# A change to a kernel

A Trainium2 kernel in Tile. Each change is traced through the code before it is run; then its result is given, and at the end why.

## The inputs

From the reference program:

~~~python
D_MODEL = 1024
BATCH = 1
SEQ = 2048
DEPTH = 1
D_MIX = 2 * D_MODEL
D_MLSTM = D_MIX // 2
NH_MLSTM = 8
DH_MLSTM = D_MLSTM // NH_MLSTM
MLSTM_CHUNK = 128
D_LRU = D_MIX - D_MLSTM
NB_LRU = 8
BS_LRU = D_LRU // NB_LRU
LRU_C = 8.0
CONV_W = 4
N_EXPERTS = 32
N_GROUPS = 8
EXPERTS_PER_GROUP = N_EXPERTS // N_GROUPS
TOP_K = 2
D_FF = D_MODEL // 2
MOE_BLOCK = 128
DEEPNORM_ALPHA = (2 * DEPTH) ** 0.25
DEEPNORM_BETA = (8 * DEPTH) ** -0.25
LN_EPS = 1e-5
N_IN = 4 * D_MLSTM + 2 * NH_MLSTM + 2 * D_LRU
IN_SPLITS = (2 * D_MLSTM, 3 * D_MLSTM, 4 * D_MLSTM, 4 * D_MLSTM + NH_MLSTM,
             4 * D_MLSTM + 2 * NH_MLSTM, 4 * D_MLSTM + 2 * NH_MLSTM + D_LRU)
kernel_name = "hymba_mlstm_rglru_deepnorm_grouped_moe"
~~~

The reference program's inputs, by name, type and shape:

~~~text
x: float32 [1, 2048, 1024]
c: float32 [1, 1024]
w_ada: float32 [1, 1024, 6144]
b_ada: float32 [1, 6144]
w_in: float32 [1, 1024, 6160]
b_in: float32 [1, 6160]
w_conv_m: float32 [1, 4, 2048]
b_conv_m: float32 [1, 2048]
mh_norm_g: float32 [1, 1024]
w_conv_r: float32 [1, 4, 1024]
b_conv_r: float32 [1, 1024]
w_a: float32 [1, 8, 128, 128]
b_a: float32 [1, 1024]
w_x: float32 [1, 8, 128, 128]
b_x: float32 [1, 1024]
lru_lambda: float32 [1, 1024]
lru_norm_g: float32 [1, 1024]
w_out: float32 [1, 2048, 1024]
w_router: float32 [1024, 32]
b_router: float32 [32]
w_gate: float32 [1, 32, 1024, 512]
w_up: float32 [1, 32, 1024, 512]
w_down: float32 [1, 32, 512, 1024]
ln_g: float32 [1, 2, 1024]
ln_b: float32 [1, 2, 1024]
~~~

## The kernel

This version passes the check below. Parts that the changes do not touch are left out, as marked.

~~~python
import math
import concourse.bass as bass
import concourse.tile as tile
from concourse import mybir
from concourse.masks import make_identity
F32 = mybir.dt.float32
F32R = mybir.dt.float32r
I32 = mybir.dt.int32
AF = mybir.ActivationFunctionType
ALU = mybir.AluOpType
PSUM = bass.MemoryType.PSUM
DRAM = bass.MemoryType.DRAM
P = 128
D = 1024
S = 2048
KD = D // P
NT = S // P
CH = 512
NCHUNK = S // CH
JC = CH // P
NH = 8
EPS = 1e-5
ALPHA = 2.0 ** 0.25
NE = 32
DFF = 512
BIG = 1e30
GC0 = math.sqrt(2.0 / math.pi)
GC1 = GC0 * 0.044715
# ... lines 29 to 34 stand in the diff
    mask = cn["mask"]
    tri = cn["tri"]
    ones = cn["ones"]
    expm = cn["mhalf"]
    tiny = cn["tiny"]
    w_in = A["w_in"][0]
    import contextlib
    es = contextlib.ExitStack()
    with es:
        kp = es.enter_context(tc.tile_pool(name="kp", bufs=1))
        sp = es.enter_context(tc.tile_pool(name="sp", bufs=4))
        xp = es.enter_context(tc.tile_pool(name="xp", bufs=4))
        ps = es.enter_context(tc.tile_pool(name="ps", bufs=1, space=PSUM))
        start = tc.tile_pool(name="start", bufs=1)
        stp = start.__enter__()
        def mm(*a, **k):
            tc.keep_in_program_order(nc.tensor.matmul(*a, **k))
        def tpose(o, i, idn=ident):
            tc.keep_in_program_order(nc.tensor.transpose(o, i, idn))
        def X(shape=(P, D)):
            return xp.tile(list(shape), F32, tag="x", name="x")
        def T(tag, bufs=1, shape=(P, CH), dt=F32):
            return tp.tile(list(shape), dt, tag=tag, name=tag, bufs=bufs)
        def pacc():
            return ps.tile([P, CH], F32, tag="acc", name="acc", bufs=3)
        def ptr():
            return ps.tile([P, CH], F32, tag="tr", name="tr", bufs=2)
        stA = stp.tile([P, P], F32, name="stA")
        nc.sync.dma_start(stA[96:104], A["c"].rearrange("o (k p) -> (o k) p", p=P))
        nc.sync.dma_start(stA[0:64], A["w_conv_m"][0].rearrange("k (n p) -> k n p", p=P))
        nc.sync.dma_start(stA[64:96], A["w_conv_r"][0].rearrange("k (n p) -> k n p", p=P))
        nc.sync.dma_start(stA[104:120], A["b_ada"][0, 0:2 * D].rearrange("(n p) -> n p", p=P))
        nc.sync.dma_start(stA[120:128], A["lru_lambda"][0].rearrange("(n p) -> n p", p=P))
        zt = {}
        def load_x(c):
            zt[c] = []
            for j in range(JC):
                x = X()
                r0 = c * CH + j * P
                nc.sync.dma_start(x, A["x"][0, r0:r0 + P, :])
                zt[c].append(x)
        def norm_x(c):
            for x in zt[c]:
# ... lines 78 to 80 left out
                mv = sp.tile([P, 2], F32, tag="mv", name="mv")
                nc.vector.bn_aggr(mv, st.rearrange("p a b -> p (a b)"))
                rs = sp.tile([P, 1], F32, tag="rs", name="rs")
                nc.vector.tensor_scalar(rs, mv[:, 1:2], EPS, None, ALU.add)
                nc.gpsimd.tensor_tensor(rs, rs, expm[:, 0:1], ALU.pow)
                nc.vector.tensor_scalar(x, x, mv[:, 0:1], rs, ALU.subtract, ALU.mult)
        load_x(0)
        wa_t = []
        for k in range(KD):
            wa = stp.tile([P, 2 * D], F32, tag="wa", name="wa", bufs=4)
            nc.sync.dma_start(wa, A["w_ada"][0, k * P:(k + 1) * P, 0:2 * D])
            wa_t.append(wa)
        stB = stp.tile([P, P], F32, name="stB")
        nc.gpsimd.memset(stB, 0.0)
        for lo, n, src in ((0, 32, A["b_in"][0, 0:4096]), (32, 16, A["b_in"][0, 4112:6160]),
                           (48, 16, A["b_conv_m"][0]), (64, 8, A["b_conv_r"][0]),
                           (72, 8, A["b_a"][0]), (80, 8, A["b_x"][0]),
                           (88, 8, A["mh_norm_g"][0]), (96, 8, A["lru_norm_g"][0])):
            nc.sync.dma_start(stB[lo:lo + n], src.rearrange("(n p) -> n p", p=P))
        colA = kp.tile([P, P], F32, name="colA")
        colB = kp.tile([P, P], F32, name="colB")
        for st, col in ((stA, colA), (stB, colB)):
            t = ptr()
            tpose(t[:, :P], st, ident)
            nc.vector.tensor_copy(col, t[:, :P])
        norm_x(0)
        cc = kp.tile([P, KD], F32, name="cc")
# ... lines 108 to 135 left out
        nc.vector.tensor_scalar(cn["gcol"][:, 0:8], colB[:, 88:96], 0.5, None, ALU.mult)
        nc.vector.tensor_copy(cn["gcol"][:, 8:16], colB[:, 96:104])
# ... lines 138 to 169 left out
        for i in range(2):
            v_ = kp.tile([P, JC, 130], F32, name=f"vaug{i}")
            nc.gpsimd.memset(v_[:, :, 128:130], 1.0)
            vaug.append(v_)
        decb = kp.tile([P, 2, NH, JC], F32, name="decb")
        colsC = [kp.tile([P, JC, 24], F32, name=f"colsC{i}") for i in range(2)]
        gcar = kp.tile([NH, 1], F32, name="gcar")
        nc.gpsimd.memset(gcar, 0.0)
        bif = kp.tile([40, 1], F32, name="bif")
        nc.gpsimd.memset(bif, 0.0)
        stk = kp.tile([40, CH], F32, name="stk")
        nc.gpsimd.memset(stk, 0.0)
        wif = stp.tile([P, KD * 40], F32, name="wif").rearrange("p (k n) -> p k n", n=40)
# ... lines 183 to 185 left out
        nc.sync.dma_start(bif[0:8], A["b_in"][0, 4096:4104].rearrange("(h o) -> h o", o=1))
        nc.sync.dma_start(bif[32:40], A["b_in"][0, 4104:4112].rearrange("(h o) -> h o", o=1))
        ifh = kp.tile([P, KD, 40], F32R, name="ifh")
        ifl = kp.tile([P, KD, 40], F32R, name="ifl")
        nc.scalar.activation(ifh, wif, AF.Copy)
        nc.vector.tensor_sub(ifl, wif, ifh.bitcast(F32))
        start.__exit__(None, None, None)
        tp = es.enter_context(tc.tile_pool(name="tp", bufs=1))
        rp = es.enter_context(tc.tile_pool(name="rp", bufs=2))
        wp = es.enter_context(tc.tile_pool(name="wp", bufs=5))
        up = es.enter_context(tc.tile_pool(name="up", bufs=2))
        uT = {}
        def emit_uT(c):
            uh = up.tile([P, KD, CH], F32R, tag="uh", name="uh")
            ul = up.tile([P, KD, CH], F32R, tag="ul", name="ul")
            uT[c] = (uh, ul)
            return [lambda ks=ks: emit_uT_k(c, ks) for ks in ((0, 1), (2, 3), (4, 5), (6, 7))]
        def emit_uT_k(c, ks):
            uh, ul = uT[c]
            for k in ks:
                t = ptr()
                for j in range(JC):
                    tpose(t[:, j * P:(j + 1) * P], zt[c][j][:, k * P:(k + 1) * P])
                u = T("th" if k % 2 else "y", 1 if k % 2 else 2)
                nc.scalar.activation(uh[:, k, :], t, AF.Identity, scale=sc1[:, k:k + 1], bias=sh1[:, k:k + 1])
                nc.scalar.activation(u, t, AF.Identity, scale=sc1[:, k:k + 1], bias=sh1[:, k:k + 1])
                nc.vector.tensor_sub(ul[:, k, :], u, uh[:, k, :].bitcast(F32))
        seq = []
        for half in range(2):
            for h in range(NH):
                for base in (4112, 5136, 0, 1024, 2048, 3072):
                    seq.append(base + h * P)
        wq = {}
        wstate = {"next": 0, "free": 5}
        def load_w(most=99):
            while wstate["free"] > 0 and wstate["next"] < min(len(seq), most):
                i = wstate["next"]
                col = seq[i]
                raw = rp.tile([P, KD, P], F32, tag="raw", name="raw")
                nc.sync.dma_start(raw, w_in[:, col:col + P].rearrange("(k p) n -> p k n", p=P))
                wh = wp.tile([P, KD, P], F32R, tag="wh", name="wh")
                wl = wp.tile([P, KD, P], F32R, tag="wl", name="wl")
                nc.scalar.activation(wh, raw, AF.Copy)
                nc.vector.tensor_sub(wl, raw, wh.bitcast(F32))
                wq[i] = (wh, wl)
                wstate["next"] += 1
                wstate["free"] -= 1
        def proj(wh, wl, c, m=P):
            uh, ul = uT[c]
            p = pacc()
            n = 0
            for k in range(KD):
                for a, b in ((wh, ul), (wh, uh), (wl, uh)):
# ... lines 239 to 253 stand in the diff
            nc.scalar.activation(ift, p[0:40], AF.Identity, bias=bif)
            cc_ = colsC[c % 2]
            r = {}
            def g1():
                t = ptr()[:, :JC * 40].rearrange("p (j n) -> p j n", n=40)
                for j in range(JC):
                    tpose(t[:, j, :], ift[:, j * P:(j + 1) * P], ident[:40, :40])
                r["i"] = t[:, :, 0:8]
                f = sp.tile([P, JC, NH], F32, tag="gf", name="gf", bufs=1)
# ... lines 263 to 265 left out
                nc.vector.scalar_tensor_tensor(f, f, 0.0, z, ALU.min, ALU.subtract)
                r["lf"] = f
            def g2():
                pb = ptr()[:, 480:480 + JC * NH].rearrange("p (j n) -> p j n", n=NH)
                mm(pb, tri, r["lf"], start=True, stop=True)
# ... lines 271 to 275 left out
            def g3():
                t = ptr()
                for j in range(JC):
                    tpose(t[0:40, j * P:(j + 1) * P], r["ab"][:, j, :])
                a, b, g = T("l1", 1)[0:NH], T("l2", 1)[0:NH], T("l3", 1)[0:NH]
                nc.scalar.activation(a, t[0:8], AF.Copy)
                nc.scalar.activation(b, t[32:40], AF.Copy)
                mp = sp.tile([NH, JC], F32, tag="mp", name="mp")
                nc.vector.tensor_copy(mp[:, 0:1], gcar)
                for j in range(JC):
                    js = slice(j * P, (j + 1) * P)
                    e_ = (j + 1) * P
                    nc.vector.tensor_tensor_scan(g[:, js], ones[0:NH], a[:, js], mp[:, j:j + 1], ALU.mult, ALU.max)
                    nxt = mp[:, j + 1:j + 2] if j < JC - 1 else gcar
                    nc.vector.tensor_add(nxt, g[:, e_ - 1:e_], b[:, e_ - 1:e_])
                g3_ = g.rearrange("h (j t) -> h j t", t=P)
                nc.sync.dma_start(rows_dram[0, :, c * CH:(c + 1) * CH], g)
# ... lines 293 to 295 left out
                nc.sync.dma_start(rows_dram[1, :, c * CH:(c + 1) * CH], wi)
                dc = sp.tile([NH, JC], F32, tag="dc", name="dc")
                nc.vector.tensor_sub(dc, mp, g[:, P - 1:CH:P])
                nc.scalar.activation(dc, dc, AF.Exp)
                nc.sync.dma_start(dec_dram[c], dc)
                nc.sync.dma_start(decb[:, c % 2], dec_dram[c:c + 1].to_broadcast([P, NH, JC]))
# ... lines 302 to 305 left out
                nc.scalar.activation(stk[32:40], b, AF.Exp, scale=-1.0)
            def g4():
                t = ptr()[:, :JC * 40].rearrange("p (j n) -> p j n", n=40)
                for j in range(JC):
                    tpose(t[:, j, :], stk[:, j * P:(j + 1) * P], ident[:40, :40])
                nc.vector.tensor_copy(cc_[:, :, 8:16], t[:, :, 0:8])
                nc.vector.tensor_scalar(cc_[:, :, 16:24], t[:, :, 32:40], SQRT_DH, None, ALU.mult)
            at(1, g1)
            at(2, g2)
            at(3, g3)
            at(5, g4)
            end_slot()
        def conv(x, w0, w1, w2, w3, bias, tag):
            y = T(tag, 2)
            nc.gpsimd.tensor_scalar(y, x[:, 0:CH], w0, bias, ALU.mult, ALU.add)
            for s_, w in ((1, w1), (2, w2), (3, w3)):
                nc.vector.scalar_tensor_tensor(y, x[:, s_:s_ + CH], w, y, ALU.mult, ALU.add)
            return y
        def evac_halo(p, hi, bias, tag):
            x = T(tag, 1, (P, CH + 4))
# ... lines 326 to 329 left out
        def head(h, c, W):
# ... lines 331 to 338 left out
            for nm in ("q", "k"):
# ... lines 340 to 345 left out
                th = T("th", 1)
# ... lines 347 to 403 left out
            def p3():
                for pr in range(JC // 2):
# ... lines 406 to 413 left out
                    mv = sp.tile([P, 2, 2], F32, tag="mv2", name="mv2")
# ... lines 415 to 441 left out
        def lru(b, c, W):
# ... lines 443 to 455 left out
            g2 = T("l4", 1)
# ... lines 457 to 494 left out
            def q3():
# ... lines 496 to 499 left out
                nc.scalar.activation(y, t2, AF.Copy)
                nc.sync.dma_start(y_dram[8 + b, :, c * CH:(c + 1) * CH], y)
            at(1, q1)
            at(4, q2)
            at(6, q3)
            end_slot()
        def ada_part(i):
            acc = X()
            for k in range(KD):
                wa = X()
                nc.sync.dma_start(wa, A["w_ada"][0, k * P:(k + 1) * P, (2 + i) * D:(3 + i) * D])
                if k == 0:
                    nc.vector.tensor_scalar(acc, wa, cc[:, 0:1], None, ALU.mult)
                else:
                    nc.vector.scalar_tensor_tensor(acc, wa, cc[:, k:k + 1], acc, ALU.mult, ALU.add)
            row = X()[0:1]
            nc.sync.dma_start(row, A["b_ada"][:, (2 + i) * D:(3 + i) * D])
            for q in range(2):
                p = pacc()
                mm(p[0:1], ones[:, 0:1], acc[:, q * CH:(q + 1) * CH], start=True, stop=True)
                nc.vector.tensor_add(row[:, q * CH:(q + 1) * CH], row[:, q * CH:(q + 1) * CH], p[0:1])
            if i == 2:
                nc.vector.tensor_scalar(row, row, 1.0, None, ALU.add)
            nc.sync.dma_start(mods_dram[i:i + 1], row)
# ... lines 524 to 530 left out
        def take(names, last):
            W = {}
            for nm in names:
# ... lines 534 to 539 left out
                W[nm] = (*wq.pop(i), done)
            return W
        def unit(f, idx, cs, names):
            last = [False]
            W = take(names, last)
            for n, c in enumerate(cs):
                last[0] = (n == len(cs) - 1)
                yield
                f(idx, c, W)
        for half in range(2):
            cs = (2 * half, 2 * half + 1)
            if half == 0:
                for q, f in enumerate(emit_uT(1)):
                    at(min(q, 2), f)
            gates(cs[0])
            for n in range(NH):
                for k, _ in enumerate(unit(lru, n, cs, ("x", "g"))):
                    if n == 0 and k == 0 and half == 1:
                        for q, f in enumerate(emit_uT(3)):
                            at(min(q // 2, 1), f)
                    if n == 0 and k == 1:
                        gates(cs[1])
                for k, _ in enumerate(unit(head, n, cs, ("q", "k", "v", "o"))):
                    if half == 0 and n == NH - 1 and k == 1:
                        for q, f in enumerate(emit_uT(2)):
                            at(q, f)
                if half == 0 and n < 4:
                    ada_part(n)
                if half == 0 and n == NH - 2:
                    load_x(2)
                    norm_x(2)
# ... lines 571 to 598 stand in the diff
        nc.gpsimd.iota(it32, pattern=[[1, NE]], base=0, channel_multiplier=0, allow_small_or_imprecise_dtypes=True)
        it8b = kp.tile([P, 8], F32, name="it8b")
        it32b = kp.tile([P, NE], F32, name="it32b")
        nc.vector.tensor_scalar(it8b, it8, 64.0, None, ALU.add)
# ... lines 603 to 682 stand in the diff
                for k in range(4):
# ... lines 684 to 695 stand in the diff
            nc.vector.tensor_add(sel, aff, brow)
            v = sel.rearrange("p (g b) -> p g b", b=2)
            hi = sp.tile([P, 16], F32, tag="hi", name="hi")
            lo = sp.tile([P, 16], F32, tag="lo", name="lo")
            nc.vector.tensor_max(hi, v[:, :, 0], v[:, :, 1])
            nc.vector.tensor_tensor(lo, v[:, :, 0], v[:, :, 1], ALU.min)
            h2 = hi.rearrange("p (g a) -> p g a", a=2)
            l2 = lo.rearrange("p (g a) -> p g a", a=2)
            gs = sp.tile([P, 8], F32, tag="gs", name="gs")
            g2 = sp.tile([P, 8], F32, tag="g2", name="g2")
            g3 = sp.tile([P, 8], F32, tag="g3", name="g3")
            nc.vector.tensor_max(gs, h2[:, :, 0], h2[:, :, 1])
            nc.vector.tensor_tensor(g2, h2[:, :, 0], h2[:, :, 1], ALU.min)
            nc.vector.tensor_max(g3, l2[:, :, 0], l2[:, :, 1])
            nc.vector.tensor_max(g2, g2, g3)
            nc.vector.tensor_add(gs, gs, g2)
            def first(vals, n, it, itb, tag):
                m = sp.tile([P, 1], F32, tag="m" + tag, name="m" + tag)
                nc.vector.tensor_reduce(m, vals, mybir.AxisListType.X, ALU.max)
                c = sp.tile([P, n], F32, tag="c" + tag, name="c" + tag)
                nc.vector.tensor_scalar(c, vals, m, -64.0, ALU.is_ge, ALU.mult)
                nc.vector.tensor_add(c, c, itb)
                nc.vector.tensor_reduce(m, c, mybir.AxisListType.X, ALU.min)
                nc.vector.tensor_scalar(c, it, m, None, ALU.is_equal)
                return c, m
            og, _ = first(gs, 8, it8, it8b, "g")
            nc.vector.tensor_scalar(og, og, 1.0, BIG, ALU.subtract, ALU.mult)
            nc.vector.tensor_add(sel.rearrange("p (g e) -> p g e", e=4), sel.rearrange("p (g e) -> p g e", e=4),
                                 bc(og[:, :, None], [P, 8, 4]))
# ... lines 725 to 731 stand in the diff
                nc.vector.tensor_reduce(gt[:, j:j + 1], tmp, mybir.AxisListType.X, ALU.add)
# ... lines 733 to 775 stand in the diff
        ps = es.enter_context(tc.tile_pool(name="ps3", bufs=2, space=PSUM))
        def mm(*a, **k):
            tc.keep_in_program_order(nc.tensor.matmul(*a, **k))
        def tpose(o, i, idn=ident):
            tc.keep_in_program_order(nc.tensor.transpose(o, i, idn))
# ... lines 781 to 787 stand in the diff
            while nload[0] < min(upto, 12 * NE):
                e, i = divmod(nload[0], 12)
                t = rp.tile([P, D], F32, tag="raw", name="raw")
                if i < 8:
                    k = i // 2
                    src = A["w_up" if i % 2 else "w_gate"][0, e, 256 * k:256 * (k + 1), :]
                    nc.sync.dma_start(t.rearrange("p (k f) -> p k f", f=DFF), src.rearrange("(k p) f -> p k f", p=P))
                else:
                    nc.sync.dma_start(t, A["w_down"][0, e, P * (i - 8):P * (i - 7), :])
                raws[nload[0]] = t
                nload[0] += 1
        def split(e, a, b):
            hs = []
            for i in range(12 * e + a, 12 * e + b):
                load(i + 1)
                t = raws.pop(i)
                h = wp.tile([P, D], F32R, tag="wh", name="wh")
                lo = wp.tile([P, D], F32R, tag="wl", name="wl")
                nc.scalar.activation(h, t, AF.Copy)
                nc.vector.tensor_sub(lo, t, h.bitcast(F32))
# ... lines 808 to 824 stand in the diff
                pt = ps.tile([P, CH], F32, tag="tr", name="tr", bufs=2)
                for k in range(4):
                    kk = 4 * q + k
                    tpose(pt[:, k * P:(k + 1) * P], xg[:, kk * P:(kk + 1) * P])
# ... lines 829 to 837 stand in the diff
                if ks[0] == 0:
                    pg[half] = [ps.tile([P, CH], F32, tag="gu", name="gu", bufs=4)[:, 0:256] for _ in range(2)]
                for k in ks:
                    fs = slice((k % 2) * DFF + 256 * half, (k % 2) * DFF + 256 * half + 256)
                    ws = w[2 * (k // 2):2 * (k // 2) + 2]
                    for pp, (wh, wl) in zip(pg[half], ws):
                        mm(pp, xl[:, k, :], wh[:, fs], start=(k == 0), stop=False)
                    for pp, (wh, wl) in zip(pg[half], ws):
                        mm(pp, xh[:, k, :], wl[:, fs], start=False, stop=False)
# ... lines 847 to 855 stand in the diff
                pt = ps.tile([P, CH], F32, tag="tr", name="tr", bufs=2)[:, 0:256]
                for k in range(2):
                    tpose(pt[:, k * P:(k + 1) * P], hd[:, k * P:(k + 1) * P])
                hh = tp.tile([P, 256], F32R, tag="hh", name="hh", bufs=2)
                hl = tp.tile([P, 256], F32R, tag="hl", name="hl", bufs=2)
                nc.scalar.activation(hh, pt, AF.Copy)
                nc.vector.tensor_sub(hl, pt, hh.bitcast(F32))
                for k in range(2):
                    hT[2 * half + k] = (hh[:, k * P:(k + 1) * P], hl[:, k * P:(k + 1) * P])
            def down(k):
                dh, dl = w[8 + k]
                hh, hl = hT[k]
                for n in range(2):
                    ns = slice(n * CH, (n + 1) * CH)
                    mm(pd[n], hl, dh[:, ns], start=(k == 0), stop=False)
                    mm(pd[n], hh, dl[:, ns], start=False, stop=False)
                    mm(pd[n], hh, dh[:, ns], start=False, stop=(k == 3))
            gu(0, range(0, 8))
            hd = silu(0)
            gu(1, range(0, 6))
            hid_t(hd, 0)
            gu(1, range(6, 8))
            hd = silu(1)
            pd = [ps.tile([P, CH], F32, tag="pd", name="pd", bufs=2) for _ in range(2)]
            down(0)
            down(1)
            hid_t(hd, 1)
# ... lines 883 to 894 stand in the diff
        w = split(0, 0, LOOK)
        for e in range(NE):
# ... lines 897 to 943 stand in the diff
            mv = sp.tile([P, 2], F32, tag="mv", name="mv")
            nc.vector.bn_aggr(mv, st.rearrange("p a b -> p (a b)"))
# ... lines 946 to 957 stand in the diff
        cp = es.enter_context(tc.tile_pool(name="cp", bufs=1))
        dp = es.enter_context(tc.tile_pool(name="dp", bufs=1, space=DRAM))
        cn = consts(tc, cp)
        y_dram = dp.tile([16, P, S], F32, name="y_dram")
# ... lines 962 to 975 stand in the diff
    ident = cp.tile([P, P], F32, name="ident")
    make_identity(nc, ident)
    ones = cp.tile([P, P], F32, name="ones")
    nc.gpsimd.memset(ones, 1.0)
    mask = cp.tile([P, P], F32, name="mask")
    nc.gpsimd.memset(mask, 0.0)
    nc.gpsimd.affine_select(mask, mask, pattern=[[1, P]], compare_op=ALU.is_ge, fill=BIG, base=0,
                            channel_multiplier=-1)
    tri = cp.tile([P, P], F32, name="tri")
    nc.gpsimd.affine_select(tri, ones, pattern=[[1, P]], compare_op=ALU.is_ge, fill=0.0, base=0,
                            channel_multiplier=-1)
    cn["tri"] = tri
    mhalf = cp.tile([P, 8], F32, name="mhalf")
    nc.gpsimd.memset(mhalf, -0.5)
# ... lines 990 to 996 stand in the diff
_INS = ["x", "c", "w_ada", "b_ada", "w_in", "b_in", "w_conv_m", "b_conv_m", "mh_norm_g", "w_conv_r", "b_conv_r",
        "w_a", "b_a", "w_x", "b_x", "lru_lambda", "lru_norm_g", "w_out", "w_router", "b_router",
        "w_gate", "w_up", "w_down", "ln_g", "ln_b"]
def kernel(**inputs):
    import numpy as np
    import concourse.bacc as bacc
    from concourse.bass_utils import run_bass_kernel_spmd
    nc = bacc.Bacc("TRN2", target_bir_lowering=False, num_devices=1)
    arrays, A = {}, {}
    for name in _INS:
        a = np.ascontiguousarray(inputs[name])
        arrays[f"in_{name}_dram"] = a
        A[name] = nc.dram_tensor(f"in_{name}_dram", a.shape, mybir.dt.from_np(a.dtype), kind="ExternalInput").ap()
    out = nc.dram_tensor("out_0_dram", (1, S, D), F32, kind="ExternalOutput").ap()
    with tile.TileContext(nc) as tc:
        program(tc, A, out)
    r = run_bass_kernel_spmd(nc, [arrays], core_ids=[0])
    return r.results[0]["out_0_dram"]
~~~

## The check

Each version is built for the chip and then run in the instruction-level simulator with its race detector on. The run must end, and the outputs must be finite and agree with the reference within bounds. A version can fail by a data race, a semaphore race, a deadlock, NaN or inf, wrong values, a read of memory that it has not written, or a refusal by the build. The simulator fills memory that was never written with NaN and refuses most reads of bytes that still belong to an earlier tile. Tile gives a tile its slot at its first write; tiles of one tag take their slots in the order in which the code first writes them, while other ready work may be reordered; a deadlock over slots is found when the kernel is built. The race detector takes semaphore waits and drains, with what follows from them, as order. Queue order serves between TensorE's matmuls and transposes, except in the row-tile case below; on another engine it does not order a compute instruction's write after an earlier compute instruction's read, whatever the distance. It also counts as data races, when nothing orders them, two engines on one PSUM bank and 32-partition quadrant, reads included; two matmuls from different row tiles of one tiling mode into one bank and quadrant; and two Pool instructions in which different Q7 cores both read or both write the same 16 partitions, the cores being counted from each operand's start partition. A wait on an engine's compute instruction covers its earlier compute instructions. Most reads of SBUF or PSUM bytes last written under another tensor's name are refused, padding included.

## Change 1, to the kernel above

~~~diff
--- before.py
+++ after.py
@@ -29,6 +29,20 @@
 SQRT_DH = math.sqrt(128.0)
 def bc(ap, shape):
     return ap.to_broadcast(shape)
+class Slots:
+    def __init__(self):
+        self.n = 0
+        self.pieces = {}
+    def at(self, d, f):
+        self.pieces.setdefault(self.n + d, []).append(f)
+    def end(self):
+        n = self.n
+        self.n += 1
+        for f in self.pieces.pop(n, []):
+            f()
+    def drain(self):
+        while self.pieces:
+            self.end()
 def mixer_phase(tc, A, cn, y_dram, rows_dram, dec_dram, mods_dram):
     nc = tc.nc
     ident = cn["ident"]
@@ -239,15 +253,8 @@
                     mm(p[:m], a[:, k, :], b[:, k, :], start=(n == 0), stop=(n == 3 * KD - 1))
                     n += 1
             return p
-        slot = [0]
-        pieces = {}
-        def at(d, f):
-            pieces.setdefault(slot[0] + d, []).append(f)
-        def end_slot():
-            n = slot[0]
-            slot[0] += 1
-            for f in pieces.pop(n, []):
-                f()
+        slots = Slots()
+        at, end_slot = slots.at, slots.end
         def gates(c):
             p = proj(ifh, ifl, c, 40)
             ift = T("l1", 1)[0:40]
@@ -571,28 +578,64 @@
             if half == 0:
                 load_x(3)
                 norm_x(3)
-        while pieces:
-            end_slot()
-def out_phase(tc, A, cn, y_dram, mods_dram, x1_dram, u2_dram, list_dram):
+        slots.drain()
+def out_phase(tc, A, cn, y_dram, mods_dram, z_dram, u2_dram, list_dram):
     nc = tc.nc
-    ident, ones, tri, expm, gcol, gates = (cn[k] for k in ("ident", "ones", "tri", "mhalf", "gcol", "gates"))
+    ident, ones, tri, expm, gcol = (cn[k] for k in ("ident", "ones", "tri", "mhalf", "gcol"))
     from contextlib import ExitStack
     with ExitStack() as es:
-        wop = es.enter_context(tc.tile_pool(name="wop", bufs=1))
-        rp = es.enter_context(tc.tile_pool(name="rp2", bufs=2))
         kp = es.enter_context(tc.tile_pool(name="kp2", bufs=1))
         tp = es.enter_context(tc.tile_pool(name="tp2", bufs=2))
         sp = es.enter_context(tc.tile_pool(name="sp2", bufs=2))
+        rp = es.enter_context(tc.tile_pool(name="rp2", bufs=2))
+        wop = es.enter_context(tc.tile_pool(name="wop", bufs=1))
         ps = es.enter_context(tc.tile_pool(name="ps2", bufs=2, space=PSUM))
+        slots = Slots()
         def mm(*a, **k):
             tc.keep_in_program_order(nc.tensor.matmul(*a, **k))
         def tpose(o, i, idn=ident):
             tc.keep_in_program_order(nc.tensor.transpose(o, i, idn))
-        fill = tp.tile([P, D], F32, tag="u2", name="fill").bitcast(I32)[:, 0:512]
-        nc.gpsimd.iota(fill, pattern=[[0, 4], [1, P]], base=2 * S, channel_multiplier=0)
-        nc.sync.dma_start(list_dram.rearrange("(p f) o -> p (f o)", f=512), fill)
-        ids = kp.tile([P, 2, NT], I32, name="ids")
-        nc.gpsimd.iota(ids, pattern=[[S, 2], [P, NT]], base=0, channel_multiplier=1)
+        woh = [None] * 16
+        wol = [None] * 16
+        for m in range(16):
+            woh[m] = wop.tile([P, D], F32R, name=f"woh{m}")
+            wol[m] = wop.tile([P, D], F32R, name=f"wol{m}")
+        order = list(range(15, -1, -1))
+        def load_wo(m, i):
+            tag = "x" if i % 2 else "u2"
+            raw = tp.tile([P, D], F32, tag=tag, name=tag, bufs=2)
+            nc.sync.dma_start(raw, A["w_out"][0, m * P:(m + 1) * P, :])
+            nc.scalar.activation(woh[m], raw, AF.Copy, scale=gcol[:, m:m + 1])
+            nc.vector.scalar_tensor_tensor(wol[m], raw, gcol[:, m:m + 1], woh[m].bitcast(F32),
+                                           ALU.mult, ALU.subtract)
+        ysp = {}
+        def load_y(t):
+            hs = {}
+            for q in (1, 0):
+                raw = rp.tile([P, 8, P], F32, tag="yr", name="yr", bufs=2)
+                nc.sync.dma_start(raw, y_dram[8 * q:8 * q + 8, :, t * P:(t + 1) * P].rearrange("k p t -> p k t"))
+                h = rp.tile([P, 8, P], F32R, tag="yh", name="yh", bufs=3)
+                lo = rp.tile([P, 8, P], F32R, tag="yl", name="yl", bufs=3)
+                nc.scalar.activation(h, raw, AF.Copy)
+                nc.vector.tensor_sub(lo, raw, h.bitcast(F32))
+                hs[q] = (h, lo)
+            ysp[t] = hs
+        for i, m in enumerate(order[:2]):
+            load_wo(m, i)
+        load_y(0)
+        for i, m in enumerate(order[2:]):
+            load_wo(m, i)
+        rowt = {}
+        for nm, src in (("g1", mods_dram[0:1]), ("sh2", mods_dram[1:2]), ("sc2", mods_dram[2:3]),
+                        ("lg", A["ln_g"][0, 0:1]), ("lb", A["ln_b"][0, 0:1])):
+            rowt[nm] = kp.tile([P, D], F32, name="row_" + nm)
+            nc.sync.dma_start(rowt[nm], src.to_broadcast([P, D]))
+        for nm in ("lg", "lb"):
+            nc.gpsimd.tensor_scalar(rowt[nm], rowt[nm], ALPHA, None, ALU.mult)
+        wr = kp.tile([P, KD, NE], F32, name="wr")
+        brow = kp.tile([P, NE], F32, name="brow")
+        nc.sync.dma_start(wr, A["w_router"].rearrange("(k p) n -> p k n", p=P))
+        nc.sync.dma_start(brow, A["b_router"].rearrange("(o n) -> o n", o=1).to_broadcast([P, NE]))
         it8 = kp.tile([P, 8], F32, name="it8")
         it32 = kp.tile([P, NE], F32, name="it32")
         nc.gpsimd.iota(it8, pattern=[[1, 8]], base=0, channel_multiplier=0, allow_small_or_imprecise_dtypes=True)
@@ -603,80 +646,58 @@
         nc.vector.tensor_scalar(it32b, it32, 64.0, None, ALU.add)
         macc = kp.tile([P, NE], F32, name="macc")
         nc.gpsimd.memset(macc, 0.0)
-        wr = kp.tile([P, KD, NE], F32, name="wr")
-        brow = kp.tile([P, NE], F32, name="brow")
-        woh, wol = [], []
-        for m in range(16):
-            tag = "x" if m % 2 else "u2"
-            raw = tp.tile([P, D], F32, tag=tag, name=tag, bufs=2)
-            nc.sync.dma_start(raw, A["w_out"][0, m * P:(m + 1) * P, :])
-            h = wop.tile([P, D], F32R, name=f"woh{m}")
-            lo = wop.tile([P, D], F32R, name=f"wol{m}")
-            nc.scalar.activation(h, raw, AF.Copy, scale=gcol[:, m:m + 1])
-            nc.vector.scalar_tensor_tensor(lo, raw, gcol[:, m:m + 1], h.bitcast(F32), ALU.mult, ALU.subtract)
-            woh.append(h)
-            wol.append(lo)
-        rowt = {}
-        for nm, src in (("g1", mods_dram[0:1]), ("sh2", mods_dram[1:2]), ("sc2", mods_dram[2:3]),
-                        ("lg", A["ln_g"][0, 0:1]), ("lb", A["ln_b"][0, 0:1])):
-            rowt[nm] = kp.tile([P, D], F32, name="row_" + nm)
-            nc.sync.dma_start(rowt[nm], src.to_broadcast([P, D]))
-        nc.sync.dma_start(wr, A["w_router"].rearrange("(k p) n -> p k n", p=P))
-        nc.sync.dma_start(brow, A["b_router"].rearrange("(o n) -> o n", o=1).to_broadcast([P, NE]))
-        ysp = {}
-        def load_y(t):
-            hs = []
-            for q in range(2):
-                raw = rp.tile([P, 8, P], F32, tag="yr", name="yr", bufs=2)
-                nc.sync.dma_start(raw, y_dram[8 * q:8 * q + 8, :, t * P:(t + 1) * P].rearrange("k p t -> p k t"))
-                h = rp.tile([P, 8, P], F32R, tag="yh", name="yh", bufs=3)
-                lo = rp.tile([P, 8, P], F32R, tag="yl", name="yl", bufs=3)
-                nc.scalar.activation(h, raw, AF.Copy)
-                nc.vector.tensor_sub(lo, raw, h.bitcast(F32))
-                hs.append((h, lo))
-            ysp[t] = hs
-        def stats(x):
+        src = kp.tile([P, NT, 2, 2], I32, name="src")
+        nc.gpsimd.iota(src[:, :, :, 0], pattern=[[P, NT], [2 * S, 2]], base=0, channel_multiplier=1)
+        srcf = src.bitcast(F32)
+        def rstd(mv, eps):
+            rs = sp.tile([P, 1], F32, tag="rs", name="rs")
+            nc.vector.tensor_scalar(rs, mv[:, 1:2], eps, None, ALU.add)
+            nc.gpsimd.tensor_tensor(rs, rs, expm[:, 0:1], ALU.pow)
+            return rs
+        def stats(x, eps):
             st = sp.tile([P, 2, 6], F32, tag="st", name="st")
             for i in range(2):
                 nc.vector.bn_stats(st[:, i, :], x[:, i * 512:(i + 1) * 512])
             mv = sp.tile([P, 2], F32, tag="mv", name="mv")
             nc.vector.bn_aggr(mv, st.rearrange("p a b -> p (a b)"))
-            rs = sp.tile([P, 1], F32, tag="rs", name="rs")
-            nc.vector.tensor_scalar(rs, mv[:, 1:2], EPS, None, ALU.add)
-            nc.gpsimd.tensor_tensor(rs, rs, expm[:, 0:1], ALU.pow)
-            return mv, rs
+            return mv, rstd(mv, eps)
         def project(t):
             x = tp.tile([P, D], F32, tag="x", name="x", bufs=2)
             nc.sync.dma_start(x, A["x"][0, t * P:(t + 1) * P, :])
             po = [ps.tile([P, CH], F32, tag=f"po{n}", name=f"po{n}", bufs=2) for n in range(2)]
             hs = ysp.pop(t)
-            for m in range(16):
+            for i, m in enumerate(order):
                 h, lo = hs[m // 8]
                 k = m % 8
                 for n in range(2):
                     ns = slice(n * CH, (n + 1) * CH)
-                    mm(po[n], lo[:, k, :], woh[m][:, ns], start=(m == 0), stop=False)
+                    mm(po[n], lo[:, k, :], woh[m][:, ns], start=(i == 0), stop=False)
                 for n in range(2):
                     ns = slice(n * CH, (n + 1) * CH)
                     mm(po[n], h[:, k, :], wol[m][:, ns], start=False, stop=False)
-                    mm(po[n], h[:, k, :], woh[m][:, ns], start=False, stop=(m == 15))
+                    mm(po[n], h[:, k, :], woh[m][:, ns], start=False, stop=(i == 15))
+                if i in (3, 7, 11):
+                    slots.end()
             u = tp.tile([P, D], F32, tag="u2", name="u2", bufs=2)
             for n in range(2):
                 ns = slice(n * CH, (n + 1) * CH)
                 nc.vector.tensor_mul(u[:, ns], po[n], rowt["g1"][:, ns])
                 nc.vector.scalar_tensor_tensor(x[:, ns], x[:, ns], ALPHA, u[:, ns], ALU.mult, ALU.add)
-            mv, rs = stats(x)
-            nc.vector.tensor_scalar(x, x, mv[:, 0:1], rs, ALU.subtract, ALU.mult)
-            nc.vector.tensor_mul(x, x, rowt["lg"])
-            nc.gpsimd.tensor_add(x, x, rowt["lb"])
-            nc.sync.dma_start(x1_dram[t * P:(t + 1) * P, :], x)
-            mv, rs = stats(x)
-            nc.vector.tensor_scalar(u, x, mv[:, 0:1], rs, ALU.subtract, ALU.mult)
-            nc.vector.tensor_mul(u, u, rowt["sc2"])
-            nc.gpsimd.tensor_add(u, u, rowt["sh2"])
+            mv, rs = stats(x, EPS)
+            nc.vector.scalar_tensor_tensor(x, x, mv[:, 0:1], rowt["lg"], ALU.subtract, ALU.mult)
+            nc.vector.scalar_tensor_tensor(x, x, rs, rowt["lb"], ALU.mult, ALU.add)
+            nc.sync.dma_start(z_dram[t * P:(t + 1) * P, :], x)
+            mv, rs = stats(x, EPS * ALPHA * ALPHA)
+            nc.vector.scalar_tensor_tensor(u, x, mv[:, 0:1], rowt["sc2"], ALU.subtract, ALU.mult)
+            nc.vector.scalar_tensor_tensor(u, u, rs, rowt["sh2"], ALU.mult, ALU.add)
             nc.sync.dma_start(u2_dram[t * P:(t + 1) * P, :], u)
-            return u
-        def route(t, u):
+            r = {}
+            slots.at(3, lambda: route1(t, u, r))
+            slots.at(4, lambda: route2(t, r))
+            slots.at(5, lambda: route3(t, r))
+            slots.at(7, lambda: route4(t, r))
+            slots.end()
+        def route1(t, u, r):
             uT = tp.tile([P, KD, P], F32, tag="u2T", name="u2T", bufs=1)
             for q in range(2):
                 pt = ps.tile([P, CH], F32, tag="tr", name="tr", bufs=2)
@@ -684,12 +705,17 @@
                     kk = 4 * q + k
                     tpose(pt[:, k * P:(k + 1) * P], u[:, kk * P:(kk + 1) * P])
                 nc.scalar.activation(uT[:, 4 * q:4 * q + 4, :], pt.rearrange("p (k t) -> p k t", t=P), AF.Copy)
+            r["uT"] = uT
+        def route2(t, r):
             pr = ps.tile([P, CH], F32, tag="rt", name="rt", bufs=2)
             for k in range(KD):
-                mm(pr[0:NE, 0:P], wr[:, k, :], uT[:, k, :], start=(k == 0), stop=(k == KD - 1))
+                mm(pr[0:NE, 0:P], wr[:, k, :], r["uT"][:, k, :], start=(k == 0), stop=(k == KD - 1))
             aT = sp.tile([NE, P], F32, tag="aT", name="aT")
             nc.scalar.activation(aT, pr[0:NE, 0:P], AF.Sigmoid)
-            tpose(pr[:, P:P + NE], aT, ident[:NE, :NE])
+            r["pr"], r["aT"] = pr, aT
+        def route3(t, r):
+            pr = r["pr"]
+            tpose(pr[:, P:P + NE], r["aT"], ident[:NE, :NE])
             aff = sp.tile([P, NE], F32, tag="aff", name="aff")
             nc.vector.tensor_copy(aff, pr[:, P:P + NE])
             sel = sp.tile([P, NE], F32, tag="sel", name="sel")
@@ -725,7 +751,10 @@
             o1, i1 = first(sel, NE, it32, it32b, "1")
             nc.vector.scalar_tensor_tensor(sel, o1, -3.0 * BIG, sel, ALU.mult, ALU.add)
             o2, i2 = first(sel, NE, it32, it32b, "2")
-            gt = gates[:, t, :]
+            M = sp.tile([P, NE], F32, tag="M", name="M")
+            nc.vector.tensor_add(M, o1, o2)
+            r["M"], r["o"] = M, ((o1, i1), (o2, i2))
+            gt = sp.tile([P, 2], F32, tag="gt", name="gt")
             tmp = sp.tile([P, NE], F32, tag="tmp", name="tmp")
             for j, o in ((0, o1), (1, o2)):
                 nc.vector.tensor_mul(tmp, aff, o)
@@ -733,43 +762,45 @@
             den = sp.tile([P, 1], F32, tag="den", name="den")
             nc.vector.tensor_add(den, gt[:, 0:1], gt[:, 1:2])
             nc.vector.reciprocal(den, den)
-            nc.vector.tensor_scalar(gt, gt, den, None, ALU.mult)
-            M = sp.tile([P, NE], F32, tag="M", name="M")
-            nc.vector.tensor_add(M, o1, o2)
-            rk = pr[:, 192:192 + NE]
-            mm(rk, tri, M, start=True, stop=False)
+            nc.vector.tensor_scalar(srcf[:, t, :, 1], gt, den, None, ALU.mult)
+        def route4(t, r):
+            rk = r["pr"][:, 192:192 + NE]
+            mm(rk, tri, r["M"], start=True, stop=False)
             mm(rk, ones, macc, start=False, stop=True)
-            for j, (o, i) in enumerate(((o1, i1), (o2, i2))):
+            for j, (o, i) in enumerate(r["o"]):
+                tmp = sp.tile([P, NE], F32, tag="tmp", name="tmp")
                 nc.vector.tensor_mul(tmp, rk, o)
-                r = sp.tile([P, 1], F32, tag="r", name="r")
-                nc.vector.tensor_reduce(r, tmp, mybir.AxisListType.X, ALU.add)
-                nc.vector.tensor_scalar(r, r, 1.0, None, ALU.subtract)
-                nc.vector.scalar_tensor_tensor(r, i, float(S), r, ALU.mult, ALU.add)
+                q = sp.tile([P, 1], F32, tag="r", name="r")
+                nc.vector.tensor_reduce(q, tmp, mybir.AxisListType.X, ALU.add)
+                nc.vector.tensor_scalar(q, q, 1.0, None, ALU.subtract)
                 ri = sp.tile([P, 1], I32, tag="ri", name="ri", bufs=4)
-                nc.vector.tensor_copy(ri, r)
+                nc.vector.scalar_tensor_tensor(ri, i, float(S), q, ALU.mult, ALU.add)
                 nc.gpsimd.indirect_dma_start(
                     out=list_dram, out_offset=bass.IndirectOffsetOnAxis(ap=ri[:, :1], axis=0),
-                    in_=ids[:, j, t:t + 1], in_offset=None)
-            nc.vector.tensor_add(macc, macc, M)
-        load_y(0)
-        pend = None
+                    in_=src[:, t, j, :], in_offset=None)
+            nc.vector.tensor_add(macc, macc, r["M"])
+        fill = tp.tile([P, D], F32, tag="u2T", name="fill", bufs=1).bitcast(I32)
+        nc.gpsimd.memset(fill, 0)
+        nc.gpsimd.iota(fill.rearrange("p (q f c) -> p q f c", q=4, c=2)[:, :, :, 0], pattern=[[0, 4], [1, P]],
+                       base=S, channel_multiplier=0)
+        nc.sync.dma_start(list_dram.rearrange("(p f) c -> p (f c)", p=P), fill)
+        zero = tp.tile([P, D], F32, tag="u2T", name="zero", bufs=1)
+        nc.gpsimd.memset(zero, 0.0)
+        nc.sync.dma_start(z_dram[S:S + P, :], zero)
         for t in range(NT):
             if t + 1 < NT:
                 load_y(t + 1)
-            u = project(t)
-            if pend is not None:
-                route(*pend)
-            pend = (t, u)
-        route(*pend)
+            project(t)
+        slots.drain()
         pc = ps.tile([P, CH], F32, tag="rt", name="rt", bufs=2)
         mm(pc[:, 0:NE], ones, macc, start=True, stop=True)
         nc.vector.tensor_copy(cn["cnt"], pc[:, 0:NE])
-def moe_phase(tc, A, cn, u2_dram, list_dram, y2_dram, nstat=4):
+def moe_phase(tc, A, cn, u2_dram, list_dram, z_dram, mods_dram, nstat=4):
     nc = tc.nc
     ident, cnt = cn["ident"], cn["cnt"]
     from contextlib import ExitStack
     with ExitStack() as es:
-        rp = es.enter_context(tc.tile_pool(name="rp3", bufs=7))
+        rp = es.enter_context(tc.tile_pool(name="rp3", bufs=6))
         wp = es.enter_context(tc.tile_pool(name="wp3", bufs=16))
         tp = es.enter_context(tc.tile_pool(name="tp3", bufs=2))
         sp = es.enter_context(tc.tile_pool(name="sp3", bufs=4))
@@ -781,7 +812,7 @@
         nblk = sp.tile([P, NE], I32, name="nblk", bufs=1)
         nc.vector.tensor_scalar(nblk, cnt, P - 1, None, ALU.add)
         nc.vector.tensor_scalar(nblk, nblk, 7, None, ALU.arith_shift_right)
-        RAW = 7
+        RAW = 6
         raws = {}
         nload = [0]
         def load(upto):
@@ -808,17 +839,20 @@
                 hs.append((h, lo))
                 load(i + 1 + RAW)
             return hs
+        g2row = tp.tile([P, D], F32, name="g2row", bufs=1)
+        nc.sync.dma_start(g2row, mods_dram[3:4].to_broadcast([P, D]))
         def fetch(off, v=""):
-            idx = sp.tile([P, 1], I32, tag="idx" + v, name="idx", bufs=4)
+            idx = sp.tile([P, 2], I32, tag="idx" + v, name="idx", bufs=3)
             nc.sync.dma_start(idx, list_dram[bass.ds(off, P), :])
-            tok = sp.tile([P, 1], I32, tag="tok" + v, name="tok", bufs=4)
-            nc.vector.tensor_scalar(tok, idx, S - 1, None, ALU.bitwise_and)
+            rows = sp.tile([P, 2], I32, tag="rows" + v, name="rows", bufs=3)
+            nc.vector.tensor_scalar(rows[:, 0:1], idx[:, 0:1], S - 1, None, ALU.bitwise_and)
+            nc.vector.tensor_scalar(rows[:, 1:2], idx[:, 0:1], 2 * S - 1, None, ALU.bitwise_and)
             xg = tp.tile([P, D], F32, tag="xg" + v, name="xg", bufs=1)
             nc.gpsimd.indirect_dma_start(out=xg, out_offset=None, in_=u2_dram,
-                                         in_offset=bass.IndirectOffsetOnAxis(ap=tok[:, :1], axis=0))
-            return idx, xg, v
+                                         in_offset=bass.IndirectOffsetOnAxis(ap=rows[:, :1], axis=0))
+            return (idx, rows), xg, v
         def turn(f):
-            idx, xg, v = f
+            ir, xg, v = f
             xh = tp.tile([P, KD, P], F32R, tag="xh" + v, name="xh", bufs=1 if v else 2)
             xl = tp.tile([P, KD, P], F32R, tag="xl" + v, name="xl", bufs=1 if v else 2)
             for q in range(2):
@@ -829,9 +863,9 @@
                 p3 = pt.rearrange("p (k t) -> p k t", t=P)
                 nc.scalar.activation(xh[:, 4 * q:4 * q + 4, :], p3, AF.Copy)
                 nc.vector.tensor_sub(xl[:, 4 * q:4 * q + 4, :], p3, xh[:, 4 * q:4 * q + 4, :].bitcast(F32))
-            return idx, xh, xl
+            return ir, xh, xl, v
         def block(w, f, filler=None):
-            idx, xh, xl = f
+            (idx, rows), xh, xl, v = f
             hT = {}
             pg = {}
             def gu(half, ks):
@@ -847,9 +881,8 @@
                         mm(pp, xh[:, k, :], wh[:, fs], start=False, stop=(k == KD - 1))
             def silu(half):
                 g, u = pg[half]
-                th = tp.tile([P, 256], F32, tag="th", name="th", bufs=2)
-                nc.scalar.activation(th, g, AF.Tanh, scale=0.5)
-                nc.vector.scalar_tensor_tensor(th, th, 1.0, g, ALU.add, ALU.mult)
+                th = tp.tile([P, 256], F32, tag="th", name="th", bufs=1)
+                nc.scalar.activation(th, g, AF.Silu)
                 nc.vector.tensor_mul(th, th, u)
                 return th
             def hid_t(hd, half):
@@ -883,12 +916,16 @@
             nxt = filler() if filler else None
             down(2)
             down(3)
-            yo = tp.tile([P, D], F32, tag="yo", name="yo", bufs=2)
+            yo = tp.tile([P, D], F32, tag="yo" + v, name="yo", bufs=1)
             for n in range(2):
-                nc.scalar.activation(yo[:, n * CH:(n + 1) * CH], pd[n], AF.Copy, scale=0.5)
-            nc.gpsimd.indirect_dma_start(out=y2_dram, out_offset=bass.IndirectOffsetOnAxis(ap=idx[:, :1], axis=0),
-                                         in_=yo, in_offset=None)
-            return nxt
+                ns = slice(n * CH, (n + 1) * CH)
+                nc.vector.scalar_tensor_tensor(yo[:, ns], pd[n], idx.bitcast(F32)[:, 1:2], g2row[:, ns],
+                                               ALU.mult, ALU.mult)
+            return nxt, (yo, rows)
+        def store(o):
+            yo, rows = o
+            nc.gpsimd.indirect_dma_start(out=z_dram, out_offset=bass.IndirectOffsetOnAxis(ap=rows[:, 1:2], axis=0),
+                                         in_=yo, in_offset=None, compute_op=ALU.add)
         LOOK = 4
         load(RAW)
         cur = turn(fetch(0))
@@ -897,47 +934,44 @@
             w += split(e, LOOK, 12)
             if e + 1 < NE:
                 f = fetch((e + 1) * S)
-                nxt = block(w, cur, lambda: turn(f))
+                nxt, o = block(w, cur, lambda: turn(f))
                 wn = split(e + 1, 0, LOOK)
             else:
-                block(w, cur)
+                _, o = block(w, cur)
                 nxt = wn = None
             n = nc.values_load(cnt[0:1, e:e + 1], min_val=0, max_val=S)
-            def more(b):
-                with tc.If(n > b * P):
-                    if b < nstat:
-                        block(w, turn(fetch(e * S + b * P, "i")))
-                        more(b + 1)
+            def more(b, f):
+                store(block(w, turn(f))[1])
+                with tc.If(n > (b + 1) * P):
+                    if b + 1 < nstat:
+                        more(b + 1, fetch(e * S + (b + 1) * P, "i"))
                     else:
                         nb = nc.values_load(nblk[0:1, e:e + 1], min_val=0, max_val=S // P)
                         with tc.For_i(nstat, nb, 1) as i:
-                            block(w, turn(fetch(i * P + e * S, "i")))
-            more(1)
+                            store(block(w, turn(fetch(i * P + e * S, "i")))[1])
+            with tc.If(n > P) as cmp:
+                f = fetch(e * S + P, "i")
+                store(o)
+                more(1, f)
+            with cmp.Else():
+                store(o)
             cur, w = nxt, wn
-def last_phase(tc, A, cn, x1_dram, y2_dram, mods_dram, out):
+def last_phase(tc, A, cn, z_dram, out):
     nc = tc.nc
-    expm, gates = cn["mhalf"], cn["gates"]
+    expm = cn["mhalf"]
     from contextlib import ExitStack
     with ExitStack() as es:
         kp = es.enter_context(tc.tile_pool(name="kp4", bufs=1))
-        tp = es.enter_context(tc.tile_pool(name="tp4", bufs=4))
+        tp = es.enter_context(tc.tile_pool(name="tp4", bufs=6))
         sp = es.enter_context(tc.tile_pool(name="sp4", bufs=4))
         rowt = {}
-        for nm, src in (("g2", mods_dram[3:4]), ("lg", A["ln_g"][0, 1:2]), ("lb", A["ln_b"][0, 1:2])):
+        for nm, src in (("lg", A["ln_g"][0, 1:2]), ("lb", A["ln_b"][0, 1:2])):
             rowt[nm] = kp.tile([P, D], F32, name="row_" + nm)
             nc.sync.dma_start(rowt[nm], src.to_broadcast([P, D]))
         for t in range(NT):
             ts = slice(t * P, (t + 1) * P)
             x = tp.tile([P, D], F32, tag="x", name="x")
-            nc.sync.dma_start(x, x1_dram[ts, :])
-            ya = tp.tile([P, D], F32, tag="ya", name="ya")
-            nc.sync.dma_start(ya, y2_dram[t * P:(t + 1) * P, :])
-            yb = tp.tile([P, D], F32, tag="yb", name="yb")
-            nc.sync.dma_start(yb, y2_dram[S + t * P:S + (t + 1) * P, :])
-            nc.scalar.activation(ya, ya, AF.Copy, scale=gates[:, t, 0:1])
-            nc.vector.scalar_tensor_tensor(ya, yb, gates[:, t, 1:2], ya, ALU.mult, ALU.add)
-            nc.gpsimd.tensor_mul(ya, ya, rowt["g2"])
-            nc.vector.scalar_tensor_tensor(x, x, ALPHA, ya, ALU.mult, ALU.add)
+            nc.sync.dma_start(x, z_dram[ts, :])
             st = sp.tile([P, 2, 6], F32, tag="st", name="st")
             for i in range(2):
                 nc.vector.bn_stats(st[:, i, :], x[:, i * 512:(i + 1) * 512])
@@ -946,12 +980,9 @@
             rs = sp.tile([P, 1], F32, tag="rs", name="rs")
             nc.vector.tensor_scalar(rs, mv[:, 1:2], EPS, None, ALU.add)
             nc.gpsimd.tensor_tensor(rs, rs, expm[:, 0:1], ALU.pow)
-            nb = sp.tile([P, 1], F32, tag="nb", name="nb")
-            nc.vector.scalar_tensor_tensor(nb, mv[:, 0:1], -1.0, rs, ALU.mult, ALU.mult)
-            nc.scalar.activation(x, x, AF.Identity, scale=rs, bias=nb)
-            nc.vector.tensor_mul(x, x, rowt["lg"])
-            nc.vector.tensor_add(x, x, rowt["lb"])
-            nc.sync.dma_start(out[0, ts, :], x)
+            nc.vector.scalar_tensor_tensor(x, x, mv[:, 0:1], rowt["lg"], ALU.subtract, ALU.mult)
+            nc.vector.scalar_tensor_tensor(x, x, rs, rowt["lb"], ALU.mult, ALU.add)
+            nc.scalar.dma_start(out[0, ts, :], x)
 def program(tc, A, out):
     from contextlib import ExitStack
     with ExitStack() as es:
@@ -962,14 +993,13 @@
         rows_dram = dp.tile([2, NH, S], F32, name="rows_dram")
         dec_dram = dp.tile([NCHUNK, NH, JC], F32, name="dec_dram")
         mods_dram = dp.tile([4, D], F32, name="mods_dram")
-        x1_dram = dp.tile([S, D], F32, name="x1_dram")
+        z_dram = dp.tile([S + P, D], F32, name="z_dram")
         u2_dram = dp.tile([S, D], F32, name="u2_dram")
-        list_dram = dp.tile([NE * S, 1], I32, name="list_dram")
-        y2_dram = dp.tile([2 * S + P, D], F32, name="y2_dram")
+        list_dram = dp.tile([NE * S, 2], I32, name="list_dram")
         mixer_phase(tc, A, cn, y_dram, rows_dram, dec_dram, mods_dram)
-        out_phase(tc, A, cn, y_dram, mods_dram, x1_dram, u2_dram, list_dram)
-        moe_phase(tc, A, cn, u2_dram, list_dram, y2_dram)
-        last_phase(tc, A, cn, x1_dram, y2_dram, mods_dram, out)
+        out_phase(tc, A, cn, y_dram, mods_dram, z_dram, u2_dram, list_dram)
+        moe_phase(tc, A, cn, u2_dram, list_dram, z_dram, mods_dram)
+        last_phase(tc, A, cn, z_dram, out)
 def consts(tc, cp):
     nc = tc.nc
     cn = {}
@@ -990,7 +1020,6 @@
     tiny = cp.tile([P, 1], F32, name="tiny")
     nc.gpsimd.memset(tiny, 1e-34)
     cn["gcol"] = cp.tile([P, 16], F32, name="gcol")
-    cn["gates"] = cp.tile([P, NT, 2], F32, name="gates")
     cn["cnt"] = cp.tile([P, NE], I32, name="cnt")
     cn.update(ident=ident, ones=ones, mask=mask, mhalf=mhalf, tiny=tiny)
     return cn
~~~

### Trace

1. Hunks in order.
- `Slots` class; the mixer's `at`/`end_slot` become its methods.
- `out_phase` head: `w_out` loaded from m=15 down (tags `x`, `u2`); `load_y` takes q=1 first; rows `lg`, `lb` scaled by ALPHA; `src` [P,16,2,2] I32 replaces `ids`.
- `project`: reversed `order`, fused norms, writes `z_dram`; routing cut into `route1..4` at slots +3, +4, +5, +7 (tags `u2T`, `tr`, `rt`, `M`, `gt`, `tmp`, `ri`).
- `fill` and `zero` on tag `u2T`; `list_dram` two columns wide.
- `moe_phase`: `raw` 7→6, `g2row`, `idx`/`rows` [P,2], `AF.Silu`, `th` bufs 1, `yo`/`yoi` bufs 1, accumulating `store` inside If/Else.
- `last_phase` reads `z_dram` alone and stores from the ACT queue; `program` and `consts` follow.

2. Mixer. `Slots.at`, `end` and `drain` repeat the removed lines statement for statement, so the trace order is unchanged.

3. Slot arithmetic. `project(t)` ends slot 4t at i=3, 4t+1 at i=7, 4t+2 at i=11 and 4t+3 at its close. The `at` calls run with n=4t+3, which gives:
- `route1(t)` at 4t+6, i=11 of t+1;
- `route2(t)` at 4t+7, close of t+1;
- `route3(t)` at 4t+8, i=3 of t+2;
- `route4(t)` at 4t+10, i=11 of t+2, registered ahead of `route1(t+1)`.

For t=0 these are slots 6, 7, 8, 10. For t=15 they are 66, 67, 68, 70, all run by `slots.drain()` before `mm(pc[:, 0:NE], ones, macc, ...)`.

4. Can a tag run dry while TensorE is held in program order?
- `u2`, 2 slots: u(t+1) needs the slot of u(t-1), last read on chip at 4t+2, before it is written.
- `u2T`, 1 slot: `fill`, `zero`, then uT(t), written at 4t+6 and read at 4t+7.
- `rt`, 2 slots: pr(t) lives 4t+7 to 4t+10, and the next starts at 4t+11.
- `c1`, `m1`, `c2`, `m2`, `M`: written 4t+8, read 4t+10, next written 4t+12.
- `yh`/`yl`, 3 slots: (t+1, q=1) takes the third slot. (t+1, q=0) waits for (t, q=1), which m=15..8 free at i=7. The pieces before i=7 need only the sigmoid of an earlier tile, which does not depend on that slot.

No cycle forms.

5. PSUM in `out_phase`. `po0`, `po1`, `tr` and `rt` at 2 each make 8 banks. The `po` groups stay open while routing matmuls run, and `start=(i == 0)`, `stop=(i == 15)` follow the new order. The Trainium skill, "PSUM — Partial Sum Buffer", says a first matmul clears the written-bits of its own bank only. The routing matmuls target `tr` and `rt` tiles, which are other banks. Inside `pr`, the logits group closes before the transpose, and `rk` opens its group with `start=True` after `aff` was copied out.

6. `src`. The name is rebound after the `for nm, src in` loop has ended. The iota writes column 0 as p + 128t + 4096j, and `srcf[:, t, :, 1]` gets both gates in `route3(t)`. `in_=src[:, t, j, :]` is read in `route4(t)`, so both words are written first, under the one tile. `macc` is read by `rk` and then updated in each `route4`, in t order. `ri` takes e·2048 + rank − 1, at most 65535, exact in fp32.

7. `list_dram`. It has 65536×2 words, which is 128×1024, the size of `fill`. `memset(fill, 0)` covers every word, so the padding gate is 0.0. Row p·512+f gets 2048 + f mod 128.
- Padding row r: `& (S - 1)` gives r mod 128, a valid `u2_dram` row; `& (2 * S - 1)` gives 2048 + r mod 128, at most 2175 of 2176 rows.
- Real entry 4096+700: both masks give 700.

All indices are in bounds.

8. The accumulating `store`. The Trainium skill, "DMA: Bandwidth & Descriptors", states that accumulation needs the GpSimd queue, that scatter indices must be unique within one DMA, and that an accumulate must wait for any earlier access to the same bytes.
- Queue: `nc.gpsimd.indirect_dma_start`.
- Uniqueness: a token enters an expert once, since `o1` is pushed down by `-3.0 * BIG` before the second choice; padding rows of an aligned block of 128 differ.
- First read: rows 0..2047 come from `dma_start(z_dram[t * P:(t + 1) * P, :], x)` and rows 2048..2175 from `dma_start(z_dram[S:S + P, :], zero)`.
- Order: `z_dram` is a pool tile and each `store` names all of it as `out`, so Tile sees a write after a write and makes each store wait for the previous one.

Padding rows add a finite value times 0.0.

9. Control flow. `If(n > P)` fetches block 1, stores `o`, then `more(1)` runs block 1. Block 2 runs if n>256, block 3 if n>384, and `For_i(4, nb)` if n>512. For n=64 the Else alone stores `o`. For n=300 blocks 0, 1, 2 run. Each path stores `o` exactly once. `yo` (1 slot) is next written in `block` of e+1, traced after the Else. Blocks inside the If use `yoi`, `idxi`, `rowsi`, so they do not ask for the slot that `o` holds. `idx` and `rows` have two live tiles of three. `th` with 1 slot is read by `hid_t(hd, 0)` before `silu(1)` writes it.

10. Operands. `scalar_tensor_tensor(yo, pd[n], idx.bitcast(F32)[:, 1:2], g2row)` has one PSUM tensor input and an fp32 pointer scalar from SBUF, all starting at partition 0. In `silu`, ScalarE reads `g` and VectorE reads `u`, separate PSUM tiles. The new GpSimd instructions touch SBUF and DRAM only. How the builder treats an offset pattern such as `rows[:, 1:2]`, the Trainium skill does not say.

11. Values. `(x - mean) * lg * rs + lb` with both rows scaled by ALPHA gives z = ALPHA·x1. Normalising z with `EPS * ALPHA * ALPHA` equals normalising x1 with EPS, so u2 is as before. The old `(tanh(g/2) + 1) * g` and the later `scale=0.5` made silu together, and both are removed. z then gains gate·y·g2 twice per token, which matches the removed `ALPHA * x + g2 * (...)`.

12. Space. `out_phase` gains 128 bytes in `src` and a small `gt`, and loses 128 bytes of `gates`; `fill` and `zero` are 4096 bytes, the size of `u2T`. `moe_phase` loses 4 KiB of `raw` and 1 KiB of `th`, gains 4 KiB of `g2row`, and `yo` plus `yoi` equal the old two slots. `last_phase` needs 24 KiB of `x` against 48 before.

13. Weighing. No step reached a fault that the printed lines make certain. The riskiest new access is the read-modify-write `store` into `z_dram` across If/Else. Its first read is closed by `nc.sync.dma_start(z_dram[S:S + P, :], zero)` with the per-tile writes, and its order by the shared pool tile. What remains open is a build refusal over the new indirect form or over `o` being read in both branches, then a race between stores. The version is expected to pass.

Verdict before the run: it passes the check (chance of passing: 66 in 100).

### Result

The version passed the check.

## Why change 1 passed

A near version deadlocked:

~~~text
DeadlockException: Deadlock detected!
Tile xg_16913 (needed by I-16916, InstDMACopy from kernel.py::851) is waiting for a slot of tag 'xgi' of pool 'tp3' (bufs=1); all of that tag's slots are held by xg_16735.
If the tiles on a line above must be live at the same time, raise bufs= for their tag or give some of them another tag.
  line 1041, in kernel: with tile.TileContext(nc) as tc:
~~~

From that version to this one:

~~~diff
--- before.py
+++ after.py
@@ -843,7 +843,7 @@
         nc.sync.dma_start(g2row, mods_dram[3:4].to_broadcast([P, D]))
         def fetch(off, v=""):
-            idx = sp.tile([P, 2], I32, tag="idx" + v, name="idx", bufs=4)
+            idx = sp.tile([P, 2], I32, tag="idx" + v, name="idx", bufs=3)
             nc.sync.dma_start(idx, list_dram[bass.ds(off, P), :])
-            rows = sp.tile([P, 2], I32, tag="rows" + v, name="rows", bufs=4)
+            rows = sp.tile([P, 2], I32, tag="rows" + v, name="rows", bufs=3)
             nc.vector.tensor_scalar(rows[:, 0:1], idx[:, 0:1], S - 1, None, ALU.bitwise_and)
             nc.vector.tensor_scalar(rows[:, 1:2], idx[:, 0:1], 2 * S - 1, None, ALU.bitwise_and)
@@ -882,5 +882,5 @@
             def silu(half):
                 g, u = pg[half]
-                th = tp.tile([P, 256], F32, tag="th", name="th", bufs=2)
+                th = tp.tile([P, 256], F32, tag="th", name="th", bufs=1)
                 nc.scalar.activation(th, g, AF.Silu)
                 nc.vector.tensor_mul(th, th, u)
@@ -942,9 +942,8 @@
             n = nc.values_load(cnt[0:1, e:e + 1], min_val=0, max_val=S)
             def more(b, f):
-                nf = fetch(e * S + (b + 1) * P, "i")
                 store(block(w, turn(f))[1])
                 with tc.If(n > (b + 1) * P):
                     if b + 1 < nstat:
-                        more(b + 1, nf)
+                        more(b + 1, fetch(e * S + (b + 1) * P, "i"))
                     else:
                         nb = nc.values_load(nblk[0:1, e:e + 1], min_val=0, max_val=S // P)
~~~

The tag that ran out of slots in the near version is `xgi`: `xg = tp.tile([P, D], F32, tag="xg" + v, name="xg", bufs=1)`. The rule comes from the message: tiles of one tag that are live together cannot outnumber `bufs`. The line `more(b + 1, fetch(e * S + (b + 1) * P, "i"))` keeps to it. Each gather is traced inside the If that uses it, after `turn` has read the previous `xg`. The kernel before the change was protected the same way by `turn(fetch(e * S + b * P, "i"))`.

The near version traced `nf = fetch(...)` at the top of `more`, ahead of `store(block(w, turn(f))[1])` and outside the If that consumes it. The build then found xg_16913 waiting for the slot of xg_16735.

The message does not say which fetches these are. The ids lie 178 apart, about one `turn` and `block` (120 matmuls, 12 transposes and the rest). So the holder is likely an `nf` written before an If, and the waiter the next fetch inside that If. How Tile releases a slot across an If is not printed.

The accumulating `store` rests on the `z_dram` tile writes and the `zero` rows. The simulator accepted it; the chip was not run.

The trace in hindsight. The forecast was right. Steps 8 and 9 decided it: `z_dram` is written before the first accumulate, and each path stores `o` once.

Step 9 counted `yoi`, `idxi` and `rowsi` but left out `xgi`, the one-slot tag on which the near version deadlocked, so that risk was never tested.

Step 8's order between stores and step 9's release of `yo` across If/Else rested on assumed builder behaviour. The result settles, for the build and simulator only, the doubts of steps 10 and 13: `rows[:, 1:2]` as an offset, `o` read in both branches, and, on the paths that this run took, a race between stores.

To carry over. When a change moves a fetch or gather relative to a `tc.If`, list every tag that the fetch allocates, with its `bufs`. For a one-slot tag, check that the previous tile's readers are traced before the next tile's first write, or at least do not wait for that write, and that no tile is carried into an If that allocates the same tag.
